# A change to a kernel

A Trainium2 kernel in raw Bass. Each change is traced through the code before it is run; then its result is given, and at the end why.

## The inputs

From the reference program:

~~~python
D_MODEL = 1024
BATCH = 1
SEQ = 256
DEPTH = 1
D_MIX = D_MODEL
CONV_CH = D_MIX // 2
CONV_WIDTH = 31
FOX_HEADS = 8
FOX_HEAD_DIM = 64
FOX_WIDTH = FOX_HEADS * FOX_HEAD_DIM
Q_BLOCK = 128
N_MEM = 256
MEM_HEADS = 4
MEM_HEAD_DIM = 128
MEM_INNER = MEM_HEADS * MEM_HEAD_DIM
D_FF = 4 * D_MODEL
EPS = 1e-6
NEG_INF = -1e30
IN_COLS = 2 * CONV_CH + 3 * FOX_WIDTH + FOX_HEADS
N_META = 16
D_MIX_2 = 2 * D_MODEL
SSD_HEAD_DIM = 64
SSD_HEADS = 24
D_SSD = SSD_HEADS * SSD_HEAD_DIM
SSD_GROUPS = 4
SSD_STATE = 128
SSD_CONV = 4
SSD_CHUNK = 128
D_XBC = D_SSD + 2 * SSD_GROUPS * SSD_STATE
D_SC = D_MIX_2 - D_SSD
SC_CONV = 3
D_IN = D_SSD + D_XBC + SSD_HEADS + 3 * D_SC
PEER_HEADS = 8
PEER_KEYS = 128
PEER_EXPERTS = PEER_KEYS * PEER_KEYS
PEER_TOPK = 16
PEER_QDIM = 256
PEER_HALF = PEER_QDIM // 2
PEER_BLOCK = 512
_drawn_inputs = setup_inputs
def setup_inputs(seed=0):
    out = dict(first_inputs(seed))
    for name, value in second_inputs(seed + 1).items():
        if name != "x":
            out[name + "_2"] = value
    return out
def setup_inputs(seed=0):
    import zlib
    import numpy as np
    out = dict(_drawn_inputs(seed))
    spreads = {}
    factors = {'conv_ln_b': 3.039, 'conv_ssd_b_2': 4.47, 'd_skip_2': 4.028, 'g_ffn_2': 3.04}
    for name, (base, spread) in spreads.items():
        noise = np.random.default_rng([zlib.crc32(name.encode()), seed]).standard_normal(out[name].shape)
        drawn = base * np.exp(spread * noise) if base else spread * noise
        out[name] = __import__('jax').numpy.asarray(drawn.astype(out[name].dtype))
    for name, factor in factors.items():
        out[name] = (out[name] * factor).astype(out[name].dtype)
    return out
~~~

## The kernel

This version passes the check below. Parts that the changes do not touch are left out, as marked.

~~~python
from contextlib import ExitStack
import numpy as np
import concourse.bass as bass
from concourse import mybir
P = 128
F32 = mybir.dt.float32
F32R = mybir.dt.float32r
U32 = mybir.dt.uint32
BF16 = mybir.dt.bfloat16
ACT = mybir.ActivationFunctionType
ALU = mybir.AluOpType
AX_X = mybir.AxisListType.X
D = 1024
KT = D // P
T = 256
TT = T // P
EPS = 1e-6
NEG = -1e30
# ... lines 19 to 22 left out
FOX_H, FOX_D = 8, 64
MEM_H, MEM_D = 4, 128
FF_CHUNKS = 4 * D // P
META = 16
SSD_H, SSD_D, SSD_G = 24, 64, 4
HG = SSD_H // SSD_G
# ... lines 29 to 75 left out
SC_TAPS_AT = (0, 2, 6, 10)
SC_GATE_AT = (12, 12, 14)
# ... lines 78 to 88 stand in the diff
class Steps:
    def __init__(self, eng, sem):
        self.eng, self.sem, self.n = eng, sem, 0
# ... lines 92 to 97 left out
def build(nc, stream, gain_cols, cols, rows, post_gains, x, mem, meta, keys_in, out, h2_spill):
    ctx = ExitStack()
    with ctx:
        def sb(name, shape, dt=F32):
            return ctx.enter_context(nc.sbuf_tensor(name, shape, dt))
        def ps(name, shape):
            return ctx.enter_context(nc.psum_tensor(name, shape, F32))
        def sem(name):
            return ctx.enter_context(nc.semaphore(name))
        raw = sb("raw", [P, SLOTS, BLK])
        wh = sb("wh", [P, SLOTS, BLK], F32R)
        wl = sb("wl", [P, SLOTS, BLK], F32R)
        x_at = (nc.sbuf_base + 31) // 32 * 32
        X = sb("X", [P, TT, D])
        xh_at = (nc.sbuf_base + 31) // 32 * 32
        xhl = sb("xhl", [P, KT, 2, TM], F32R)
        xh, xl = xhl[:, :, 0, :], xhl[:, :, 1, :]
        ident = sb("ident", [P, P])
        masks_at = (nc.sbuf_base + 31) // 32 * 32
        upper = sb("upper", [P, P])
        later = sb("later", [P, P])
        ones = sb("ones", [P, P])
        neg_half = sb("neg_half", [P, 1])
# ... lines 121 to 126 stand in the diff
        arena_at = (nc.sbuf_base + 31) // 32 * 32
        arena = sb("arena", [P, 32 * BLK])
        def at(name, shape, offset, dt=F32, base=None):
            return nc.alloc_sbuf_tensor_at(name, shape, dt, offset=(arena_at if base is None else base) + offset)
        colp = at("colp", [P, N_COLS], 0)
        rowp = at("rowp", [P, N_ROWS], 2304)
        rowg = at("rowg", [P, 3, D], 8768)
# ... lines 134 to 145 left out
        MV = at("MV", [P, TT, 512], 100384)
# ... lines 147 to 171 left out
        XDM = at("XDM", [META, D_SSD], 63104)
# ... lines 173 to 179 stand in the diff
        exs = at("exs", [P, 120], 77568)
# ... lines 181 to 209 left out
        Y = ps("Y", [P, TT, D])
        AO = ps("AO", [P, 2, 512])
        M = ps("M", [P, 2, 512])
# ... lines 213 to 218 left out
        w_used = sem("w_used")
# ... lines 220 to 223 left out
        consts = sem("consts")
# ... lines 225 to 227 left out
        norm_ss, norm_rstd, norm_scaled = sem("norm_ss"), sem("norm_rstd"), sem("norm_scaled")
        norm_turned, norm_hi, norm_lo = sem("norm_turned"), sem("norm_hi"), sem("norm_lo")
# ... lines 230 to 241 stand in the diff
        f_z, f_ln, logf, dec_done = sem("f_z"), sem("f_ln"), sem("logf"), sem("dec_done")
# ... lines 243 to 246 left out
        at_turn, at_pt, at_pv, at_hi, at_lo = (sem(n) for n in ("at_turn", "at_pt", "at_pv", "at_hi", "at_lo"))
# ... lines 248 to 251 left out
        dt_prod, dt_z, dt_ln, dt_a = sem("dt_prod"), sem("dt_z"), sem("dt_ln"), sem("dt_a")
        sc_u, sc_y, sc_hi, sc_lo = (sem(n) for n in ("sc_u", "sc_y", "sc_hi", "sc_lo"))
        tr_in, tr_out = sem("tr_in"), sem("tr_out")
# ... lines 255 to 262 stand in the diff
        grp_ss, grp_rstd, grp_y, y_turn, y_hi, y_lo = (sem(n) for n in (
            "grp_ss", "grp_rstd", "grp_y", "y_turn", "y_hi", "y_lo"))
# ... lines 265 to 272 stand in the diff
        LAST = {k: STREAM[k] + n for k, n in (("qk", 8), ("ag", 8), ("v", 4), ("mk", 4), ("mv", 4), ("wout", 8),
# ... lines 274 to 310 left out
        groups = [("first", 0, 0), ("second", 0, 0), ("second", 0, 1),
# ... lines 312 to 339 left out
        def _(sp):
            sp.dma_start(X[:, 0, :], x[:, 0, :]).then_inc(x_in[0], 16)
            sp.dma_start(X[:, 1, :], x[:, 1, :]).then_inc(x_in[1], 16)
            for s in range(SLOTS):
                sp.dma_start(raw[:, s, :], stream[AG_ORDER[s]]).then_inc(landed[s], 16)
            sp.dma_start(colp[:, :], cols).then_inc(par_in, 16)
            def first_blocks(b0):
                for s in range(SLOTS):
                    sp.wait_ge(split_lo, b0 + s - 3)
                    held = AG_ORDER[b0 + s] if b0 + s < 8 else b0 + s
                    sp.dma_start(raw[:, s, :], stream[held]).then_inc(landed[s], 16)
            first_blocks(SLOTS)
            sp.dma_start(memx[:, :, :], mem).then_inc(mem_in, 16)
            first_blocks(2 * SLOTS)
            sp.dma_start(rowp[:, :], rows.partition_broadcast(P)).then_inc(row_in, 16)
            for n in range(3):
                first_blocks((3 + n) * SLOTS)
                sp.dma_start(rowg[:, n, :], post_gains[n].partition_broadcast(P)).then_inc(rowg_in, 16)
            sp.dma_start(metax[:, :], meta).then_inc(meta_in, 16)
            def fetch(groups, first, place):
                with sp.Fori(*groups) as i:
                    for s in range(SLOTS):
                        sp.wait_ge(split_lo, i * SLOTS + (first + s - 3))
                        sp.dma_start(raw[:, s, :], stream[place(i, s)]).then_inc(landed[s], 16)
            fetch((6, STREAM["wout"] // SLOTS), 0, lambda i, s: i * SLOTS + s)
            for n in range(8):
                b = STREAM["wout"] + n
                sp.wait_ge(split_lo, b - 3)
# ... lines 368 to 375 stand in the diff
            fetch((STREAM["wout2"] // SLOTS, N_BLOCKS // SLOTS), 0, lambda i, s: i * SLOTS + s)
            sp.wait_ge(spilled, 16)
            sp.wait_ge(hid_lo, FF_CHUNKS + PAIRED + 28)
            sp.dma_start(fin_x[:, :, :], h2_spill).then_inc(fin_in, 16)
            sp.dma_start(fin_g[:, :], post_gains[3].partition_broadcast(P)).then_inc(fin_in, 16)
        @block.scalar
        def _(act):
            step = Steps(act, act_step)
            act.dma_start(gain[:, :], gain_cols).then_inc(gain_in, 16)
            def split(b0, j, i=0):
# ... lines 386 to 388 left out
                if not (type(i) is int and 4 * i + b < 4):
                    act.wait_ge(w_used, i * 4 + (b - 3))
                nc.scalar.copy(wh[:, s, :], raw[:, s, :]).then_inc(split_hi, 1)
# ... lines 392 to 394 left out
            def mem_scale():
                for k, (src, r, c) in enumerate(pieces()):
                    nc.scalar.activation(xn[0:r, k, :], src, ACT.Square,
                                         accum_out=stat[0:r, k:k + 1]).then_inc(norm_ss, 1)
                for k, (src, r, c) in enumerate(pieces()):
                    act.wait_ge(norm_rstd, k + 1)
# ... lines 401 to 409 left out
            def tile_squares(n, ready):
                q = NORMS.index(n)
                ready(0)
                nc.scalar.activation(junk[:, :], X[:, 0, :], ACT.Square, scale=D ** -0.5,
                                     accum_out=stat[:, 0:1]).then_inc(tile_ss, 1)
                act.wait_ge(tile_ss, 3 * q + 1)
                nc.scalar.activation(stat[:, 8:9], stat[:, 0:1], ACT.Sqrt, bias=eps[:, 0:1]).then_inc(tile_root, 1)
                for m, h in enumerate(HALVES):
                    ready(1 + m)
                    nc.scalar.activation(junk[:, h], X[:, 1, h], ACT.Square, scale=D ** -0.5,
                                         accum_out=stat[:, 1 + 2 * m:2 + 2 * m]).then_inc(tile_ss, 1)
                act.wait_ge(tile_ss, 3 * q + 3)
                act.wait_ge(tile_eps, q + 1)
                nc.scalar.activation(stat[:, 9:10], stat[:, 3:4], ACT.Sqrt, bias=stat[:, 11:12]).then_inc(tile_root, 1)
            def tile_high(n):
                for i in range(KT):
                    act.wait_ge(tile_turned, KT * NORMS.index(n) + i + 1)
                    nc.scalar.activation(xh[:, i, token_cols(n)], turn_bank(n, i)[:, 0:T], ACT.Copy,
                                         scale=gain[:, n * KT + i:n * KT + i + 1]).then_inc(tile_hi, 1)
            def norm(n, ready):
                tile_squares(n, ready)
# ... lines 431 to 437 stand in the diff
                    ins = nc.scalar.activation(xh[:, i, 0:META], meta_bank(i), ACT.Copy,
# ... lines 439 to 442 left out
            def evac(name, j, dest, n=T, scale=1.0, i=0, func=ACT.Copy):
                e = A_BASE[name] + j
                act.wait_ge(w_used, i * 4 + (STREAM[name] + j + 1))
                if func is ACT.Copy and type(scale) is float and scale == 1.0:
                    nc.scalar.copy(dest, AO[:, e % 2, 0:n]).then_inc(a_free, 1)
                else:
                    nc.scalar.activation(dest, AO[:, e % 2, 0:n], func, scale=scale).then_inc(a_free, 1)
# ... lines 450 to 457 left out
            def thin_copy(i, width, n):
                act.wait_ge(thin_prod, i + 1)
                nc.scalar.copy(thin_t[0:width, 0:n], M[0:width, 1, 0:n]).then_inc(thin_out, 1)
# ... lines 461 to 501 left out
            act.wait_ge(w_used, LAST["v"])
            nc.scalar.copy(V[:, :, :], Y[:, 0, :].rearrange("p (j c) -> p j c", j=TT)).then_inc(v_out, 1)
# ... lines 504 to 511 left out
            def turned_back(g):
                act.wait_ge(at_turn, g + 1)
                if g >= 2:
                    act.wait_ge(at_pv, g - 1)
                nc.scalar.copy(att_pt[:, g % 2, :], turned_bank(g)).then_inc(at_pt, 1)
            def values_high(g):
                act.wait_ge(at_pv, g + 1)
                src, dh, _ = outputs(g)
                nc.scalar.copy(dh, src).then_inc(at_hi, 1)
            for s in range(8):
                if s < FOX_GROUPS:
                    exponents(s)
                if s < 4:
                    evac("mk", s, MK[:, s, :])
# ... lines 526 to 532 stand in the diff
                split(STREAM["mk"] + 4, s)
                if 2 <= s < 7:
# ... lines 535 to 542 left out
            for c in range(CT + 1):
# ... lines 544 to 547 left out
                if c:
                    act.wait_ge(ln_silu, c)
                    nc.scalar.copy(mixh[:, c - 1, :], SQ[:, c - 1, :]).then_inc(ln_hi, 1)
# ... lines 551 to 603 left out
            def mlp(name, n, hid, act_, ah, base):
                b0 = STREAM[name]
                def hidden(s, i):
                    b = b0 if type(i) is int and i + s == 0 else b0 + 2 * s - 1
                    act.wait_ge(w_used, i * 4 + (b + 1))
                    nc.scalar.copy(hid[:, s, :], AO[:, s, T:]).then_inc(hid_part, 1)
                def high(s, i):
                    act.wait_ge(hid_prod, i * 2 + (base + s + 1))
                    nc.scalar.copy(ah[:, s, :], act_[:, s, :]).then_inc(hid_hi, 1)
# ... lines 613 to 625 left out
                for s in range(2):
                    c = 2 * i + s
                    hidden(s, i)
                    split(up_block(b0, c) + 4, 0)
                    high(s, i)
# ... lines 631 to 636 stand in the diff
            held_back("mlp")
# ... lines 638 to 648 left out
            nc.scalar.activation(dtz[0:META, 1, 0:24], dtz[0:META, 1, 0:24], ACT.Ln, bias=1.0).then_inc(dt_ln, 1)
            nc.scalar.activation(dtz[:, 1, 24:72], dtz[:, 1, 24:72], ACT.Ln, bias=1.0).then_inc(dt_ln, 1)
# ... lines 651 to 658 left out
            xbc_groups(1, 3)
# ... lines 660 to 665 stand in the diff
                c, r, _, q = turned[n]
                act.wait_ge(tr_in, n + 1)
                dst = XT[0:r, c, 512 * q:512 * q + 512] if q < 3 else BN[0:r, c, :]
                nc.scalar.copy(dst, M[0:r, n % 2, :]).then_inc(tr_out, 1)
            for j in range(12):
# ... lines 671 to 679 left out
                act.wait_ge(w_used, STREAM["z"] + 4 * g + 4)
                nc.scalar.activation(Z[:, :, 512 * g:512 * g + 512],
                                     Y[:, g % 2, :].rearrange("p (j c) -> p j c", j=TT), ACT.Silu).then_inc(z_out, 1)
            def sc_out(n):
                act.wait_ge(w_used, STREAM["sc"] + n + 1)
                nc.scalar.copy(SCX[:, SC_ORDER[n], SC_FROM:], sc_bank(n)[:, 0:TM - SC_FROM]).then_inc(a_free, 1)
            def sc_high(k):
                act.wait_ge(sc_y, k + 1)
                nc.scalar.copy(m2h[:, XS_T + k, :], SCX[:, SC_T + k, 0:T]).then_inc(sc_hi, 1)
            def decays(k):
                act.wait_ge(seg_prod, k + 1)
# ... lines 691 to 694 left out
            def squares(c, groups=range(SSD_G)):
                if c:
                    act.wait_ge(grp_rstd, c)
                for g in groups:
# ... lines 699 to 701 left out
                    nc.scalar.activation(XT[:, c + 1, GW * g:GW * g + GW], YO[c][:, GW * g:GW * g + GW], ACT.Square,
                                         accum_out=stat[:, 24 + g:25 + g]).then_inc(grp_ss, 1)
# ... lines 704 to 846 left out
            nc.scalar.activation(fin_j[:, 0, :], fin_t[:, 0, :], ACT.Square, scale=D ** -0.5,
                                 accum_out=stat[:, 4:5]).then_inc(fin_ss, 1)
            act.wait_ge(fin_ss, 1)
            nc.scalar.activation(stat[:, 12:13], stat[:, 4:5], ACT.Sqrt, bias=eps[:, 0:1]).then_inc(fin_root, 1)
            for m, h in enumerate(HALVES):
                act.wait_ge(fin_y, 2 + m)
                nc.scalar.activation(fin_j[:, 1, h], fin_t[:, 1, h], ACT.Square, scale=D ** -0.5,
                                     accum_out=stat[:, 5 + m:6 + m]).then_inc(fin_ss, 1)
# ... lines 855 to 864 left out
        def _(dve):
# ... lines 866 to 883 left out
            def inverse(c, done):
                return nc.vector.reciprocal(stat[:, c:c + 1], stat[:, c:c + 1]).then_inc(done, 1)
# ... lines 886 to 893 left out
            def tile_low(n):
                for i in range(KT):
                    dve.wait_ge(tile_hi, KT * NORMS.index(n) + i + 1)
                    nc.vector.scalar_tensor_tensor(
                        out=xl[:, i, token_cols(n)], in0=turn_bank(n, i)[:, 0:T],
                        scalar=gain[:, n * KT + i:n * KT + i + 1],
                        in1=xh[:, i, token_cols(n)].bitcast(F32), op0=ALU.mult, op1=ALU.subtract).then_inc(tile_lo, 1)
            def norm(n):
                tile_scale(n, 0)
# ... lines 903 to 909 stand in the diff
                dve.wait_ge(meta_hi, 1)
                for i in range(KT):
                    ins = nc.vector.scalar_tensor_tensor(
                        out=xl[:, i, 0:META], in0=meta_bank(i), scalar=gain[:, 4 * KT + i:4 * KT + i + 1],
                        in1=xh[:, i, 0:META].bitcast(F32), op0=ALU.mult, op1=ALU.subtract)
# ... lines 915 to 918 left out
            def col(name, k):
# ... lines 920 to 925 stand in the diff
            split(0, 0)
# ... lines 927 to 931 left out
            nc.vector.tensor_tensor(thin_l[:, :], colp[:, COL["w_f"]:COL["w_f"] + THIN], thin_h[:, :].bitcast(F32),
                                    ALU.subtract).then_inc(thin_lo, 1)
# ... lines 934 to 1162 left out
            for r, o, n in parts:
                step(nc.vector.scalar_tensor_tensor(out=dtz[0:r, 2, o:o + 24 * n], in0=dtz[0:r, 0, o:o + 24 * n],
                                                    scalar=0.0, in1=dtz[0:r, 1, o:o + 24 * n],
                                                    op0=ALU.max, op1=ALU.add))
            step.wait()
            for r, o, n in parts:
                nc.vector.scalar_tensor_tensor(
                    out=dtz[0:r, 3, o:o + 24 * n].rearrange("p (j h) -> p j h", j=n),
# ... lines 1171 to 1176 stand in the diff
                        src = XB[:, i * 4 + j, w:w + TM]
# ... lines 1178 to 1180 left out
                        if w == 0:
                            bias = colp[:, bass.ds(i * 4 + (COL["ssd_b"] + j), 1)]
                            nc.vector.tensor_scalar(dst, src, wt, bias, ALU.mult, ALU.add).then_inc(xconv, 1)
                        else:
                            dve.wait_ge(xconv, i * 16 + (4 * w + j - 3))
                            nc.vector.scalar_tensor_tensor(out=dst, in0=src, scalar=wt, in1=dst,
                                                           op0=ALU.mult, op1=ALU.add).then_inc(xconv, 1)
# ... lines 1188 to 1196 left out
            dve.wait_ge(ac_exp, 2)
# ... lines 1198 to 1203 stand in the diff
            def heads(t, o=0):
                return t[:, o:o + GW].rearrange("p (h d) -> p h d", h=HG)
            def per_head(col0, g, n=HG, w=SSD_D):
                return exs[:, col0 + HG * g:col0 + HG * g + n][:, :, None].to_broadcast([P, n, w])
            def first_state(g):
                dve.wait_ge(st_prod, g + 1)
                nc.vector.tensor_copy(ST[:, GW * g:GW * g + GW], M[:, g % 2, 0:GW]).then_inc(st_done, 1)
# ... lines 1211 to 1213 left out
            def add_state(g, decayed):
                dve.wait_ge(st_prod, SSD_G + g + 1)
                step.wait(decayed)
                nc.vector.tensor_tensor(ST[:, GW * g:GW * g + GW], ST[:, GW * g:GW * g + GW],
                                        M[:, g % 2, 0:GW], ALU.add).then_inc(st_done, 1)
# ... lines 1219 to 1261 left out
            def add_diagonal(c, p):
                dve.wait_ge(y_prod, 8 * c + (3, 6, 8)[p])
# ... lines 1264 to 1267 left out
            def skip_and_gate(p):
                c = 1
                dve.wait_ge(y_add, 3 * c + p + 1)
                dve.wait_ge(xd_done, c + 1)
                nc.vector.tensor_tensor(YO[c][:, part(p)], YO[c][:, part(p)], XT[:, c + 1, part(p)], ALU.add)\
                    .then_inc(y_skip, 1)
                dve.wait_ge(y_skip, p)
                dve.wait_ge(z_out, 3)
                nc.vector.tensor_tensor(YO[c][:, part(p)], YO[c][:, part(p)], Z[:, c, part(p)], ALU.mult)\
                    .then_inc(y_gate, 1)
# ... lines 1278 to 1284 left out
            for k in range(16):
                c, s = divmod(k, 8)
# ... lines 1287 to 1295 stand in the diff
                        decayed = decay_state(s // 2)
# ... lines 1297 to 1422 left out
            turn(nc.vector.tensor_tensor(PA[:, 1, :, :], PD[:, 3, :, :], PD[:, 0, :, :], ALU.logical_shift_right), 0.45)
# ... lines 1424 to 1430 stand in the diff
                    turn(nc.vector.tensor_tensor(eqs[:, half, :, :],
                                                 PF[:, half, j, :][:, None, :].to_broadcast([P, TOPK, HK]),
# ... lines 1433 to 1450 left out
            for j in range(TT):
                nc.vector.tensor_tensor(NAT[:, j, 2, :].rearrange("p (k h) -> p k h", h=PEER_H),
                                        BV[:, j, :, :].rearrange("p h k -> p k h"),
                                        gsum[:, 1, PEER_H * j:PEER_H * j + PEER_H][:, None, :]
                                        .to_broadcast([P, TOPK, PEER_H]), ALU.mult).then_inc(top_nat, 1)
            while turns[1] < FIRST_TURN:
# ... lines 1457 to 1463 stand in the diff
                    dve.wait_ge(g_prod, c - 1)
                nc.vector.tensor_tensor(hots[:, s, 0, :, :], numbers[:, None, :].to_broadcast([P, BATCH, KEYS]),
                                        picks[:, 1, c * BATCH:c * BATCH + BATCH][:, :, None]
                                        .to_broadcast([P, BATCH, KEYS]), ALU.is_equal).then_inc(hot2, 1)
# ... lines 1468 to 1471 left out
                ins.then_inc(hot, 1)
# ... lines 1473 to 1485 left out
            def low_part(n, s, slot):
                dve.wait_ge(hid_hi, n + (FF_CHUNKS + 1))
                nc.vector.tensor_tensor(peer_al[:, s, :], hid[:, slot, :], peer_ah[:, s, :].bitcast(F32),
                                        ALU.subtract).then_inc(hid_lo, 1)
# ... lines 1490 to 1532 left out
            nc.vector.tensor_tensor(fin_t[:, 0, :], fin_x[:, 0, :], Y[:, 0, :], ALU.add).then_inc(fin_y, 1)
            for m, h in enumerate(HALVES):
                dve.wait_ge(y_half, 2 + m)
                nc.vector.tensor_tensor(fin_t[:, 1, h], fin_x[:, 1, h], Y[:, 1, h], ALU.add).then_inc(fin_y, 1)
            for k in range(TT):
# ... lines 1538 to 1540 left out
                for h in HALVES if k else (slice(0, D),):
                    nc.vector.scalar_tensor_tensor(out=fin_x[:, k, h], in0=fin_t[:, k, h],
                                                   scalar=stat[:, 12 + k:13 + k], in1=fin_g[:, h],
                                                   op0=ALU.mult, op1=ALU.mult).then_inc(fin_y, 1)
        @block.gpsimd
        def _(pool):
            step = Steps(pool, pool_step)
            nc.gpsimd.memset(ones[:, :], 1.0).then_inc(consts, 1)
            nc.gpsimd.memset(ident[:, :], 0.0).then_inc(consts, 1)
            nc.gpsimd.memset(mask[:, :], 0.0).then_inc(consts, 1)
            nc.gpsimd.memset(neg_half[:, :], -0.5).then_inc(consts, 1)
            pool.wait_ge(consts, 4)
            nc.gpsimd.affine_select(out=ident[:, :], in_=ident[:, :], pattern=[[-1, P]], compare_op=ALU.not_equal,
                                    fill=1.0, base=0, channel_multiplier=1).then_inc(consts, 1)
            nc.gpsimd.affine_select(out=upper[:, :], in_=ones[:, :], pattern=[[1, P]], compare_op=ALU.is_ge,
                                    fill=0.0, base=0, channel_multiplier=-1).then_inc(consts, 1)
            nc.gpsimd.affine_select(out=later[:, :], in_=ones[:, :], pattern=[[-1, P]], compare_op=ALU.is_gt,
                                    fill=0.0, base=0, channel_multiplier=1).then_inc(consts, 1)
            nc.gpsimd.affine_select(out=mask[:, :], in_=mask[:, :], pattern=[[-1, P]], compare_op=ALU.is_ge,
                                    fill=-NEG, base=0, channel_multiplier=1).then_inc(consts, 1)
            def inverse_root(dst, src, n, done):
                step(nc.gpsimd.tensor_scalar(dst, src, 1.0 / n, EPS, ALU.mult, ALU.add))
                step.wait()
                nc.gpsimd.tensor_tensor(dst, dst, neg_half[0:dst.shape[0], :].to_broadcast(list(dst.shape)), ALU.pow)\
                    .then_inc(done, 1)
            def with_eps(dst, src, done):
                nc.gpsimd.tensor_scalar(stat[:, dst:dst + 1], stat[:, src:src + 1], EPS, None, ALU.add).then_inc(done, 1)
# ... lines 1568 to 1575 left out
            for k in range(TT):
                pool.wait_ge(norm_ss, k + 1)
                inverse_root(stat[:, 8 + k:9 + k], stat[:, k:k + 1], D, norm_rstd)
            pool.wait_ge(consts, 8)
            for p in range(3):
# ... lines 1581 to 1588 stand in the diff
                r, o, dst = (META, 96, XDM) if c == 0 else (P, 48, XDD)
# ... lines 1590 to 1602 stand in the diff
                                        bc(dtz[:, 2, 24 * (c + 1):24 * (c + 2)], P), ALU.mult).then_inc(xdt_done, 1)
            def skip(c):
# ... lines 1605 to 1608 left out
            def group_norm(c):
                pool.wait_ge(grp_ss, 4 * c + 4)
# ... lines 1611 to 1621 stand in the diff
            pool.wait_ge(xdt_done, 1)
            pool.wait_ge(xdd_done, 2)
# ... lines 1624 to 1628 left out
            def skip_and_gate(c, p):
                pool.wait_ge(y_add, 3 * c + p + 1)
                pool.wait_ge(xd_done, c + 1)
                step(nc.gpsimd.tensor_tensor(YO[c][:, part(p)], YO[c][:, part(p)], XT[:, c + 1, part(p)], ALU.add))
                step.wait()
# ... lines 1634 to 1643 stand in the diff
            pool.wait_ge(w_used, LAST["wout2"])
            pool.dma_start(keys[:, :, :], keys_in).then_inc(keys_land, 16)
            pool.wait_ge(x_ready, 12)
            pool.dma_start(h2_spill, X[:, :, :]).then_inc(spilled, 16)
            norm(5)
# ... lines 1649 to 1657 stand in the diff
        def _(pe):
            def mm(o, a, b, start, stop):
                return nc.tensor.matmul(o, a, b, start=start, stop=stop)
            def wide(name, j, rh, rl, n, i=0):
# ... lines 1662 to 1667 left out
                wide_products(s, e % 2, rh, rl, n).then_inc(w_used, 1)
# ... lines 1669 to 1689 left out
            def flat(s, outs, ah, al, offs, first, last, second=None):
                for j in range(len(outs)):
                    if j and second:
                        second()
                    for n, o in enumerate(offs):
                        mm(outs[j][n], ah[j], wh[:, s, o:o + 512], first, False)
                        mm(outs[j][n], ah[j], wl[:, s, o:o + 512], False, False)
                        ins = mm(outs[j][n], al[j], wh[:, s, o:o + 512], False, last)
                return ins
            Y4 = [[Y[:, j, 0:512], Y[:, j, 512:1024]] for j in range(TT)]
            def flat_stage(name, kts, ah, al, ready):
                for i, kt in enumerate(kts[:-2]):
                    b = STREAM[name] + i
                    pe.wait_ge(split_lo, b + 1)
# ... lines 1704 to 1710 stand in the diff
                pe.wait_ge(split_lo, b0 + k + 1)
# ... lines 1712 to 1719 left out
                ins.then_inc(w_used, 1)
# ... lines 1721 to 1911 left out
            def mlp(name, n, ah, al, base):
# ... lines 1913 to 1934 left out
                last_two(name, lambda k: ah[:, k, :], lambda k: al[:, k, :],
                         lambda k: pe.wait_ge(hid_lo, base + n - 1 + k))
# ... lines 1937 to 1953 left out
            pe.wait_ge(dt_a, 2)
            a1, a2, a0 = dtz[:, 3, 24:48], dtz[:, 3, 48:72], dtz[0:META, 3, 0:24]
            mm(M[:, 1, 0:24], upper[:, :], a1, True, True)
# ... lines 1957 to 1966 stand in the diff
                    return
# ... lines 1968 to 1981 left out
            def sc_wide(n):
# ... lines 1983 to 1990 left out
                wide_into(sc_bank(n)[:, 0:TM - SC_FROM], b % SLOTS, xh[:, :, SC_FROM:], xl[:, :, SC_FROM:],
                          TM - SC_FROM).then_inc(w_used, 1)
# ... lines 1993 to 2002 left out
            def tokens(c):
                return slice(META + P * c, META + P * c + P)
            def correlate(c):
                for g in range(SSD_G):
                    ins = mm(M[:, 0, P * g:P * g + P], XS[:, XS_T + g, tokens(c)], XS[:, XS_T + SSD_G + g, tokens(c)],
# ... lines 2008 to 2017 stand in the diff
                    pe.wait_ge(cb_mask, 1)
                    pe.wait_ge(st_done, 4)
# ... lines 2020 to 2249 left out
~~~

## The check

Each version is built for the chip and then run in the instruction-level simulator with its race detector on. The run must end, and the outputs must be finite and agree with the reference within bounds. A version can fail by a data race, a semaphore race, a deadlock, NaN or inf, wrong values, a read of memory that it has not written, or a refusal by the build. The simulator fills memory that was never written with NaN and refuses most reads of bytes that still belong to an earlier tile.

## Change 1, to the kernel above

~~~diff
--- before.py
+++ after.py
@@ -78,11 +78,12 @@
 SC_HIGH_AT = (13, 13, 15)
 SC_LOW_AT = (14, 14)
 DIAGONAL_AT = {4: (0, 0), 7: (0, 1), 8: (0, 2), 12: (1, 0), 14: (1, 1)}
-SKIP_AT = {7: (0, 0), 10: (0, 1), 11: (0, 2)}
 SQUARES_AT = 12
 SC_FROM = META - 2
 PART_COLS = 512
 WARM_UP, KEEP_WARM = 32, 32
+ROWS_OF = 32
+ONE_ROW, LO_ROW = 6, 10
 def turned_tiles():
     return [(c, META if c == 0 else P, 0 if c == 0 else META + P * (c - 1), q)
             for c in range(3) for q in range(4 if c < 2 else 3)]
@@ -121,6 +122,7 @@
         eps = sb("eps", [P, 4])
         gain = sb("gain", [P, GAINS * KT])
         stat = sb("stat", [P, 48])
+        row_pick = sb("row_pick", [P, LO_ROW + 2 * FOX_H + 1])
         choice_at = (nc.sbuf_base + 31) // 32 * 32
         picks = sb("picks", [P, 3, T])
         numbers = sb("numbers", [P, KEYS])
@@ -173,7 +175,10 @@
         ST = at("ST", [P, D_SSD], 102432)
         YO = (at("YO0", [P, D_SSD], 63104), at("YO1", [P, D_SSD], 108576))
         CBM = at("CBM", [P, 4, P], 98336)
-        AU = at("AU", [P, 2, 3, P], 124192)
+        RV = at("RV", [P, HG, P], 124192, F32R)
+        RS = at("RS", [P, 2, P], 26208, F32R)
+        RA = at("RA", [P, 2, P], 27232)
+        RH = at("RH", [P, 2, P], 78048, F32R)
         EE = at("EE", [P, 2, 3, P], 127264)
         MM = at("MM", [P, 2, 3, P], 73344)
         dtz = at("dtz", [P, 4, 72], 76416)
@@ -230,12 +235,12 @@
         eps_in, half_rows = sem("eps_in"), sem("half_rows")
         tile_ss, tile_eps, tile_root = sem("tile_ss"), sem("tile_eps"), sem("tile_root")
         tile_rstd, tile_scaled = sem("tile_rstd"), sem("tile_scaled")
-        meta_ss, meta_rstd, meta_scaled = sem("meta_ss"), sem("meta_rstd"), sem("meta_scaled")
+        meta_scaled = sem("meta_scaled")
         meta_turned, meta_hi, meta_lo = sem("meta_turned"), sem("meta_hi"), sem("meta_lo")
         post_eps, post_root, fin_eps, fin_root = (sem(n) for n in ("post_eps", "post_root", "fin_eps", "fin_root"))
         tile_turned, tile_hi, tile_lo = sem("tile_turned"), sem("tile_hi"), sem("tile_lo")
         first_rows = sem("first_rows")
-        v_out, f_prod, mv_out = sem("v_out"), sem("f_prod"), sem("mv_out")
+        v_out, f_prod = sem("v_out"), sem("f_prod")
         conv_pad = sem("conv_pad")
         conv_step, conv_done = sem("conv_step"), sem("conv_done")
         conv_first = sem("conv_first")
@@ -255,8 +260,10 @@
         cb_prod, cb_mask, ac_prod, ac_exp = sem("cb_prod"), sem("cb_mask"), sem("ac_prod"), sem("ac_exp")
         xdd_w, xdd_done, xdt_done, xd_done = sem("xdd_w"), sem("xdd_done"), sem("xdt_done"), sem("xd_done")
         st_prod, st_done = sem("st_prod"), sem("st_done")
-        au_done, seg_prod, seg_exp, seg_m, y_prod = (sem(n) for n in (
-            "au_done", "seg_prod", "seg_exp", "seg_m", "y_prod"))
+        picked, line_cols, line_hi, line_lo, lines_in = (sem(n) for n in (
+            "picked", "line_cols", "line_hi", "line_lo", "lines_in"))
+        seg_prod, seg_exp, seg_m, y_prod = (sem(n) for n in (
+            "seg_prod", "seg_exp", "seg_m", "y_prod"))
         off_prod, off_done = sem("off_prod"), sem("off_done")
         pool_gate = sem("pool_gate")
         y_add, y_skip, y_gate = sem("y_add"), sem("y_skip"), sem("y_gate")
@@ -265,8 +272,8 @@
         spilled, s_prod, s_out = sem("spilled"), sem("s_prod"), sem("s_out")
         top_sub, top_exp, top_nat, top_turn, top_T = (sem(n) for n in (
             "top_sub", "top_exp", "top_nat", "top_turn", "top_T"))
-        numbered, hot, g_prod, g_out = sem("numbered"), sem("hot"), sem("g_prod"), sem("g_out")
-        hot2, ranked, curve, up_part = sem("hot2"), sem("ranked"), sem("curve"), sem("up_part")
+        indexed, hot, g_prod, g_out = sem("indexed"), sem("hot"), sem("g_prod"), sem("g_out")
+        hot2, curve, up_part = sem("hot2"), sem("curve"), sem("up_part")
         g_stored, g_in = [sem(f"g_stored{s}") for s in range(2)], [sem(f"g_in{s}") for s in range(2)]
         ln_var, ln_rstd, fin_rstd = sem("ln_var"), sem("ln_rstd"), sem("fin_rstd")
         fin_in, fin_ss, fin_y, stored = sem("fin_in"), sem("fin_ss"), sem("fin_y"), sem("stored")
@@ -368,8 +375,18 @@
                 sp.dma_start(raw[:, b % SLOTS, :], stream[STREAM["wout"] + MIX_ORDER[n]])\
                     .then_inc(landed[b % SLOTS], 16)
             fetch((STREAM["mq"] // SLOTS, STREAM["z"] // SLOTS), 0, lambda i, s: i * SLOTS + s)
+            def lines():
+                sp.wait_ge(picked, 4)
+                sp.wait_ge(line_lo, 1)
+                for g in range(SSD_G):
+                    for c in range(2):
+                        for n, r in ((0, 0), (1, LO_ROW)):
+                            o, f = ROWS_OF * g + ONE_ROW + 2 * c + n, ROWS_OF * g + r
+                            sp.dma_start(RV[o:o + 1, :, :].bitcast(F32), RS[f:f + HG, c, :].bitcast(F32)).then_inc(lines_in, 16)
             for n in range(24):
                 b = STREAM["z"] + n
+                if n == 2:
+                    lines()
                 sp.wait_ge(split_lo, b - 3)
                 held = STREAM["z"] + (12 + n if n < 12 else SC_ORDER[n - 12])
                 sp.dma_start(raw[:, b % SLOTS, :], stream[held]).then_inc(landed[b % SLOTS], 16)
@@ -431,7 +448,7 @@
                 tile_high(n)
             def meta_square():
                 nc.scalar.activation(xn[0:META, 2, :], metax[:, :], ACT.Square,
-                                     accum_out=stat[0:META, 2:3]).then_inc(meta_ss, 1)
+                                     accum_out=stat[0:META, 2:3]).then_inc(norm_ss, 1)
             def meta_high():
                 act.wait_ge(meta_turned, 1)
                 for i in range(KT):
@@ -526,7 +543,7 @@
                 if s == 7:
                     values_high(s - 2)
                     act.wait_ge(w_used, LAST["mv"])
-                    nc.scalar.copy(MV[:, :, :], Y[:, 1, :].rearrange("p (j c) -> p j c", j=TT)).then_inc(mv_out, 1)
+                    nc.scalar.copy(MV[:, :, :], Y[:, 1, :].rearrange("p (j c) -> p j c", j=TT)).then_inc(v_out, 1)
                     act.wait_ge(dec_done, 3 * FOX_H)
                     act.wait_ge(ln_xc, 1)
                     nc.scalar.activation(SQ[:, :, :], CV[:, :, :], ACT.Square).then_inc(ln_sq, 1)
@@ -631,6 +648,11 @@
                     if s == 0:
                         split(b0 + 2 * c + 4, 0)
             mlp("mlp", FF_CHUNKS, mlp_hid, mlp_act, mlp_ah, 0)
+            act.wait_ge(picked, 3)
+            act.wait_ge(meta_scaled, 1)
+            act.wait_ge(at_pv, len(groups))
+            nc.scalar.activation(RV[:, :, :], row_pick[:, LO_ROW + FOX_H:LO_ROW + FOX_H + HG][:, :, None]
+                                 .to_broadcast([P, HG, P]), ACT.Copy).then_inc(picked, 1)
             meta_high()
             post(2)
             norm(4, lambda m: act.wait_ge(x_ready, 6 + m + 1))
@@ -660,6 +682,7 @@
             act.wait_ge(ac_prod, 1)
             nc.scalar.activation(exs[:, 0:96], M[:, 1, 0:96], ACT.Exp).then_inc(ac_exp, 1)
             nc.scalar.activation(exs[0:META, 96:120], M[0:META, 1, 96:120], ACT.Exp).then_inc(ac_exp, 1)
+            nc.scalar.copy(RH[:, :, :], M[:, 1, P:3 * P].rearrange("p (c l) -> p c l", c=2)).then_inc(line_hi, 1)
             xbc_groups(3, XBC_T // 4)
             turned = turned_tiles()
             def turned_out(n):
@@ -903,7 +926,7 @@
                 tile_scale(n, 1)
                 tile_low(n)
             def meta_scale():
-                dve.wait_ge(meta_rstd, 1)
+                dve.wait_ge(norm_rstd, TT + 1)
                 nc.vector.tensor_scalar(xn[0:META, 2, :], metax[:, :], stat[0:META, 10:11], None, ALU.mult)\
                     .then_inc(meta_scaled, 1)
             def meta_low():
@@ -920,6 +943,15 @@
                 return colp[:, COL[name] + k:COL[name] + k + 1]
             nc.vector.memset(eps[:, 0:1], EPS).then_inc(eps_in, 1)
             nc.vector.memset(UP[:, :, 0:CONV_W - 1], 0.0).then_inc(conv_pad, 1)
+            dve.wait_ge(consts, 5)
+            at_row = row_pick[:, 0:LO_ROW + FOX_H]
+            nc.vector.tensor_reduce(at_row, ident[:, :].rearrange("p (g r) -> p r g", r=ROWS_OF)[:, 0:LO_ROW + FOX_H, :],
+                                    AX_X, ALU.add).then_inc(picked, 1)
+            dve.wait_ge(picked, 1)
+            nc.vector.tensor_reduce(row_pick[:, LO_ROW + 2 * FOX_H:], at_row[:, LO_ROW:], AX_X, ALU.add)\
+                .then_inc(picked, 1)
+            nc.vector.tensor_tensor(row_pick[:, LO_ROW + FOX_H:LO_ROW + 2 * FOX_H], at_row[:, 0:FOX_H],
+                                    at_row[:, LO_ROW:], ALU.add).then_inc(picked, 1)
             dve.wait_ge(gain_in, 16)
             tile_scale(0, 0)
             tile_scale(0, 1)
@@ -1171,6 +1203,12 @@
                     in0=dtz[0:r, 2, o:o + 24 * n].rearrange("p (j h) -> p j h", j=n), scalar=-1.0,
                     in1=ea[0:r, None, :].to_broadcast([r, n, SSD_H]), op0=ALU.mult, op1=ALU.mult)\
                     .then_inc(dt_a, 1)
+            dve.wait_ge(dt_a, 2)
+            dve.wait_ge(line_cols, 3)
+            for r in (0, LO_ROW):
+                nc.vector.tensor_copy(
+                    RA[:, :, :].rearrange("p c (g r) -> p c g r", r=ROWS_OF)[:, :, :, r:r + HG],
+                    dtz[:, 3, 24:72].rearrange("p (c g r) -> p c g r", c=2, g=SSD_G)).then_inc(line_cols, 1)
             def conv4(i):
                 for w in range(4):
                     for j in range(4):
@@ -1198,6 +1236,11 @@
             nc.vector.tensor_tensor(exs[0:META, 96:120], exs[0:META, 96:120], dtz[0:META, 2, 0:24], ALU.mult)\
                 .then_inc(xdd_w, 1)
             nc.vector.tensor_tensor(exs[:, 48:72], exs[:, 48:72], dtz[:, 2, 24:48], ALU.mult).then_inc(xdd_w, 1)
+            dve.wait_ge(line_hi, 1)
+            nc.vector.scalar_tensor_tensor(out=RS[:, :, :], in0=RH[:, :, :].bitcast(F32),
+                                           scalar=row_pick[:, LO_ROW + 2 * FOX_H:],
+                                           in1=M[:, 1, P:3 * P].rearrange("p (c l) -> p c l", c=2),
+                                           op0=ALU.mult, op1=ALU.subtract).then_inc(line_lo, 1)
             xbc_groups(3, XBC_T // 4)
             for j in range(12):
                 split(STREAM["z"] + 4, j)
@@ -1287,9 +1330,9 @@
                 dve.wait_ge(seg_exp, k + 1)
                 if k >= 2:
                     dve.wait_ge(y_prod, k - 1)
-                nc.vector.tensor_tensor(MM[:, k % 2, :, :], EE[:, k % 2, :, :],
-                                        CBM[:, s // 2, :][:, None, :].to_broadcast([P, 3, P]), ALU.mult)\
-                    .then_inc(seg_m, 1)
+                nc.vector.scalar_tensor_tensor(out=MM[:, k % 2, :, :], in0=EE[:, k % 2, :, :], scalar=1.0,
+                                               in1=CBM[:, s // 2, :][:, None, :].to_broadcast([P, 3, P]),
+                                               op0=ALU.min, op1=ALU.mult).then_inc(seg_m, 1)
                 if s % 2:
                     from_state(c, s // 2)
                     if c == 0:
@@ -1424,7 +1467,7 @@
             step.wait()
             turn(nc.vector.tensor_copy(PF[:, :, :, :].rearrange("p n j (k h) -> p (n j) k h", h=PEER_H),
                                        PA[:, :, :, :].rearrange("p n j (h k) -> p (n j) k h", h=PEER_H)), 0.5)
-            dve.wait_ge(ranked, 1)
+            dve.wait_ge(indexed, 2)
             for j in range(TT):
                 step.wait()
                 for half in range(2):
@@ -1457,7 +1500,6 @@
                 split(P0 + 4, turns[1])
                 turns[1] += 1
             dve.wait_ge(top_T, TT)
-            dve.wait_ge(numbered, 1)
             def one_hots(c):
                 s = c % 2
                 if c >= 2:
@@ -1581,8 +1623,8 @@
                 post(p)
                 norm(2 + p)
                 if p == 0:
-                    pool.wait_ge(meta_ss, 1)
-                    inverse_root(stat[0:META, 10:11], stat[0:META, 2:3], D, meta_rstd)
+                    pool.wait_ge(norm_ss, TT + 1)
+                    inverse_root(stat[0:META, 10:11], stat[0:META, 2:3], D, norm_rstd)
             def bc(t, r, w=SSD_D):
                 return t[:, :, None].to_broadcast([r, SSD_H, w])
             def spread_xdd(c):
@@ -1590,13 +1632,6 @@
                 nc.gpsimd.tensor_tensor(dst[0:r, :].rearrange("p (h d) -> p h d", h=SSD_H),
                                         XT[0:r, c, :].rearrange("p (h d) -> p h d", h=SSD_H),
                                         bc(exs[0:r, o:o + 24], r), ALU.mult).then_inc(xdd_done, 1)
-            def decay_inputs(k):
-                c, s = divmod(k, 8)
-                if k >= 2:
-                    pool.wait_ge(seg_prod, k - 1)
-                a = dtz[:, 3, 24 * (c + 1) + 3 * s:24 * (c + 1) + 3 * s + 3]
-                nc.gpsimd.tensor_tensor(AU[:, k % 2, :, :], a[:, :, None].to_broadcast([P, 3, P]),
-                                        upper[:, None, :].to_broadcast([P, 3, P]), ALU.mult).then_inc(au_done, 1)
             def spread_xdt(c):
                 nc.gpsimd.tensor_tensor(XDT[:, c, :].rearrange("p (h d) -> p h d", h=SSD_H),
                                         XT[:, c + 1, :].rearrange("p (h d) -> p h d", h=SSD_H),
@@ -1611,11 +1646,15 @@
                 if c:
                     pool.wait_ge(grp_y, 4 * c)
                 inverse_root(stat[:, 28:32], stat[:, 24:28], GW, grp_rstd)
+            nc.gpsimd.memset(RA[:, :, :], 0.0).then_inc(line_cols, 1)
+            pool.wait_ge(line_cols, 1)
+            for c in range(2):
+                o = ONE_ROW + 2 * c
+                nc.gpsimd.memset(RA[0:1, c, :].rearrange("p (g r) -> p g r", r=ROWS_OF)[:, :, o:o + 2], 1.0)\
+                    .then_inc(line_cols, 1)
             pool.wait_ge(xdd_w, 2)
             pool.wait_ge(tr_out, 3)
             spread_xdd(0)
-            decay_inputs(0)
-            decay_inputs(1)
             pool.wait_ge(tr_out, 7)
             spread_xdt(0)
             spread_xdd(1)
@@ -1634,10 +1673,8 @@
                 pool.wait_ge(z_out, 3)
                 nc.gpsimd.tensor_tensor(YO[c][:, part(p)], YO[c][:, part(p)], Z[:, c, part(p)], ALU.mult)\
                     .then_inc(pool_gate, 1)
-            for k in range(2, 16):
-                decay_inputs(k)
-                if k in SKIP_AT:
-                    skip_and_gate(*SKIP_AT[k])
+            for p in range(3):
+                skip_and_gate(0, p)
             group_norm(0)
             skip_and_gate(1, 0)
             group_norm(1)
@@ -1649,9 +1686,9 @@
             pool.wait_ge(spilled, 16)
             pool.wait_ge(tile_scaled, 3 * len(NORMS))
             nc.gpsimd.iota(numbers[:, :], [[1, KEYS]], base=0, channel_multiplier=0,
-                           allow_small_or_imprecise_dtypes=True).then_inc(numbered, 1)
+                           allow_small_or_imprecise_dtypes=True).then_inc(indexed, 1)
             nc.gpsimd.iota(ranks[:, :, :], [[1, TOPK + 1], [0, HK]], base=0, channel_multiplier=0,
-                           allow_small_or_imprecise_dtypes=True).then_inc(ranked, 1)
+                           allow_small_or_imprecise_dtypes=True).then_inc(indexed, 1)
             pool.wait_ge(fin_ss, 2)
             with_eps(7, 5, fin_eps)
         @block.tensor
@@ -1704,7 +1741,7 @@
                     ready(i)
                     flat(b % SLOTS, Y4, [ah[:, kt, P * j:P * j + P] for j in range(TT)],
                          [al[:, kt, P * j:P * j + P] for j in range(TT)], (0, 512), i == 0, False,
-                         (lambda: pe.wait_ge(mv_out, 1)) if i == 0 else None).then_inc(w_used, 1)
+                         (lambda: pe.wait_ge(v_out, 2)) if i == 0 else None).then_inc(w_used, 1)
                 m = len(kts) - 2
                 last_two(name, lambda i: ah[:, kts[m + i], :], lambda i: al[:, kts[m + i], :], lambda i: ready(m + i))
             def half_block(b0, half, ah, al, c0, k, between=None):
@@ -1957,10 +1994,15 @@
             mm(M[:, 1, 24:48], upper[:, :], a2, True, True)
             mm(M[:, 1, 48:72], later[:, :], a1, True, True)
             mm(M[:, 1, 72:96], ones[:, :], a1, True, True)
-            mm(M[0:META, 1, 96:120], later[0:META, 0:META], a0, True, True).then_inc(ac_prod, 1)
+            mm(M[0:META, 1, 96:120], later[0:META, 0:META], a0, True, True)
+            pe.wait_ge(line_cols, 5)
+            for c in range(2):
+                ins = mm(M[:, 1, P * (c + 1):P * (c + 2)], RA[:, c, :], upper[:, :], True, True)
+            ins.then_inc(ac_prod, 1)
             xbc_groups(3, XBC_T // 4)
             pe.wait_ge(x_ready, 9)
             pe.wait_ge(ac_exp, 2)
+            pe.wait_ge(line_lo, 1)
             turned = turned_tiles()
             def turn(n):
                 if n >= len(turned):
@@ -2008,10 +2050,14 @@
                              True, True)
                 ins.then_inc(cb_prod, 1)
             def seg(k):
-                pe.wait_ge(au_done, k + 1)
+                c, s = divmod(k, 8)
                 if k:
                     pe.wait_ge(seg_exp, k)
-                mm(AO[:, 0, 0:3 * P], later[:, :], AU[:, k % 2, :, :].rearrange("p a b -> p (a b)"),
+                else:
+                    pe.wait_ge(lines_in, 16 * 4 * SSD_G)
+                r = slice(ROWS_OF * (s // 2), ROWS_OF * (s // 2) + ROWS_OF)
+                h = slice(3 * (s % 2), 3 * (s % 2) + 3)
+                mm(AO[:, 0, 0:3 * P], RS[r, c, :], RV[r, h, :].rearrange("p a b -> p (a b)"),
                    True, True).then_inc(seg_prod, 1)
             def from_state(c, g):
                 if c == 0 and g == 0:
~~~

### Trace

1. Hunks in order.
   - Constants: `SKIP_AT` goes; `ROWS_OF = 32`, `ONE_ROW, LO_ROW = 6, 10` arrive.
   - SBUF: `row_pick` [P,27]. `AU` becomes `RV` at 124192; `RS` at 26208, `RA` at 27232, `RH` at 78048.
   - Semaphores: `meta_ss`/`meta_rstd` fold into `norm_ss`/`norm_rstd`, `mv_out` into `v_out`, `numbered`/`ranked` into `indexed`. `picked`, `line_cols`, `line_hi`, `line_lo`, `lines_in` are new; `au_done` goes.
   - SP: `lines()` at n == 2. ACT: RV fill and RH copy. DVE: row_pick, RA columns, RS, and a `min` before the mask multiply.
   - Pool: `decay_inputs` is removed, RA memsets are added, skips move into one loop.
   - PE: two RA products in M bank 1, and a new `seg` with K = 32.

2. Space. RV is 6*128*4 = 3072 bytes, 124192 to 127264, exactly AU's range and ending where EE starts. RS covers 26208–27232 and RA 27232–28256. `dtz` ends at 76416+1152 = 77568, `exs` at 77568+480 = 78048, and RH runs to 79072. `rowg` ends at 8768+12288 = 21056. Other tenants of 26208–28256 and 78048–79072 are in left-out lines. `row_pick` adds only 108 bytes.

3. row_pick. `dve.wait_ge(consts, 5)`: four memsets finish before `pool.wait_ge(consts, 4)` lets Pool go on, and the fifth increment belongs to `ident`. Each Q7 core takes instructions in order and completion joins all eight, so a later select cannot count first. The reduce over g gives at_row[p,r] = 1 where p%32 == r, for r = 0..17. After `picked` 1, column 26 sums r = 10..17 and columns 18..25 hold at_row[0:8]+at_row[10:18]. The outputs do not overlap the columns read. ACT's `wait_ge(picked, 3)` sees all three, and the RV fill makes four.

4. RA. The memset counts line_cols 1 and Pool waits for it. Ones go into partition 0 at columns 32g+6,7 for c=0 and 32g+8,9 for c=1 (counts 2, 3). DVE waits 3 and `dt_a` 2, then writes r = 0..5 and 10..15 (counts 4, 5); 48 columns split as c=2, g=4, r=6. PE waits 5. Every byte has the memset beneath it, so no NaN enters.

5. The product with `upper` gives M[32g+r, l] = inclusive cumulative sum, with 1 on the marked rows since upper[0,l] = 1. Columns 128..383 plus 0..119 lie in bank 1. Could `start=True` damage earlier columns? It clears bits, not data (the Trainium skill, PSUM page), and no group accumulates. `ac_prod` now sits on the last matmul; matmuls complete in order, so it covers all seven.

6. Bank 1 readers. ACT reads after `ac_prod`: two Exps, then RH with `line_hi`. DVE reads after `line_hi`; ACT completes in queue order, so its Exps have ended. PE waits `line_lo` before the turns that reuse M. Its `xbc_groups(3, ...)` in between stood there while ACT read the bank before as well; its banks are in left-out lines, but `evac` reads AO for such wide products. DVE takes one PSUM tensor, one SBUF tensor and a pointer scalar, which is legal.

7. RS values. Normal rows: 0*RH − M = −M, rounded into F32R. Lo rows: RH − M = −(low part). One rows: −1 for the owning c, 0 for the other. RV holds 1 at r == h and r == 10+h, and rows 6..9 receive lines. For c=0: −hi_j − lo_j + (−1)(−hi_i) + (−1)(−lo_i) = cum_i − cum_j. RS rows 8,9 are zero for c=0, so the other chunk's lines drop out. Rows 16..31 are zero. For i ≥ j this equals the old sum over j<k≤i.

8. For i < j the value was 0 and is now cum_i − cum_j, positive. EE may be large, perhaps infinite. Is that fatal? `op0=ALU.min` with 1.0 precedes the multiply, and CBM's mask must already have been zero there because the old exponential was 1. Even inf becomes 1*0 = 0. Whether an exponent passes 88 depends on data not printed; this stays a residual doubt.

9. The lines. 4 groups * 2 chunks * 2 rows = 16 DMAs, 256 increments; `seg(0)` waits 16*4*4 = 256, a full total, so partial completions cannot meet it. First: o = 6, source rows 0..5. Last: g=3, c=1, n=1: o = 96+6+2+1 = 105, source 106..111. Both sides hold 768 elements; destination [1,6,128] keeps partition as dim 0, source is [6,128]. Bitcast to F32 on both sides avoids the float32r cast that only SWDGE allows. Whether the builder objects to unequal ranks is not shown.

10. Deadlock at `lines()`? By n = 2, SP has already waited `split_lo` ≥ z−2. DVE passes `line_lo` before its last xbc splits; those last two groups are 8 tiles, and splits run four ahead. `line_lo` needs only `line_hi`, which ACT issues before its own `xbc_groups(3, ...)`. PE reaches `ac_prod` after `line_cols` 5, and Pool's memsets follow norm(4) with no new wait on PE. No cycle appears.

11. RV fill. ACT waits `meta_scaled` and `at_pv` = len(groups), covering metax and attention readers. `meta_high` next needs `meta_turned`, which depends on meta scaling anyway. DMA overwrites rows 6..9 only after `picked` 4. Between then and `seg` the only printed users are these.

12. PE `seg`: r starts at 0, 32, 64, 96 with 32 rows; all legal tile rows. Different row tiles write AO bank 0, which must not overlap. `pe.wait_ge(seg_exp, k)` puts the previous evacuation between them. The free size is 384 ≤ 512.

13. Merged counters. norm_ss: Pool's mem loop uses 1 and 2, meta adds the third on the same ACT queue; norm_rstd likewise gives 3. v_out: V copy, then MV copy, both ACT, so 2 means both. indexed 2 means both iotas, and DVE waits it before `eqs`, earlier than `one_hots`; dropping the `numbered` wait is covered.

14. Pool removal. `decay_inputs` waited `seg_prod`, protecting AU only. `skip_and_gate(0, p)` still waits `y_add`, `xd_done` and `z_out`, and `group_norm(0)` follows it.

15. The printed algebra, counts and orders hold. The riskiest access is the cross-partition DMA from RS into RV, closed by `pe.wait_ge(lines_in, 16 * 4 * SSD_G)`. Remaining doubts are hidden tenants at 26208 and 78048, and an infinite EE. The forecast is a pass.

Verdict before the run: it passes the check (chance of passing: 70 in 100).

### Result

The version produced NaN or inf.

~~~text
NonfiniteError: dt.float32@AO_set:[[1024, 128], [1, 384]]_acted has 4082 nonfinite elements, 8.304850260416668%
~~~

## Trying a fix

The message counts 4082 nonfinite elements, 8.3 percent of the 128 by 384 values that likely are `decays`' Exp of `AO`. A NaN in `RS` or `RV` would spoil whole rows or columns; 4082 is no multiple of 128. In `seg`, the product over `RS` and `RV` gives cum_l - cum_m on both sides of the diagonal. For l below m that is positive, since the steps are negative, and Exp overflows past about 88. The removed `AU` product gave zero there. Step 8 raised this, but trusted `op0=ALU.min`, which comes after Exp. The exponent must be lowered before the Exp. Adding `upper` against -1024 times `later` contributes -1024(m - l) there and exactly zero elsewhere; `later` has no further printed use after `ac_prod`.

~~~diff
--- before.py
+++ after.py
@@ -378,5 +378,5 @@
             def lines():
                 sp.wait_ge(picked, 4)
-                sp.wait_ge(line_lo, 1)
+                sp.wait_ge(line_lo, 2)
                 for g in range(SSD_G):
                     for c in range(2):
@@ -1242,4 +1242,5 @@
                                            in1=M[:, 1, P:3 * P].rearrange("p (c l) -> p c l", c=2),
                                            op0=ALU.mult, op1=ALU.subtract).then_inc(line_lo, 1)
+            nc.vector.tensor_scalar(later[:, :], later[:, :], -1024.0, None, ALU.mult).then_inc(line_lo, 1)
             xbc_groups(3, XBC_T // 4)
             for j in range(12):
@@ -2003,5 +2004,5 @@
             pe.wait_ge(x_ready, 9)
             pe.wait_ge(ac_exp, 2)
-            pe.wait_ge(line_lo, 1)
+            pe.wait_ge(line_lo, 2)
             turned = turned_tiles()
             def turn(n):
@@ -2059,5 +2060,9 @@
                 h = slice(3 * (s % 2), 3 * (s % 2) + 3)
                 mm(AO[:, 0, 0:3 * P], RS[r, c, :], RV[r, h, :].rearrange("p a b -> p (a b)"),
-                   True, True).then_inc(seg_prod, 1)
+                   True, False).then_inc(picked, 1)
+                pe.wait_ge(picked, k + 5)
+                for n in range(3):
+                    ins = mm(AO[:, 0, P * n:P * n + P], upper[:, :], later[:, :], False, n == 2)
+                ins.then_inc(seg_prod, 1)
             def from_state(c, g):
                 if c == 0 and g == 0:
~~~

Exponents below the diagonal become far negative and Exp gives zero; the kept ones gain an exact zero. `picked` stands at 4 before `seg(0)`, since `lines_in` follows SP's wait for 4, so k + 5 names the product just issued. No semaphore or SBUF is added. The risks are a left-out later reader of `later` and a refusal of mixed F32R and F32 accumulation. Both look unlikely. Chance of passing: 77 in 100.

The patched version passed the check.

The run confirms that no nonfinite value is left and that values and races pass; the patched version was not run on a chip. The patch cures the fault, since the argument itself falls before Exp. `seg` is no longer one product over 32 partitions: a PE wait and three products over all 128 partitions follow each `RS` product. SP's `sp.wait_ge(line_lo, 2)` orders more than `lines()` needs, as the DMAs read only `RS`. The wait on `picked` was not tested alone. `op0=ALU.min` is no longer needed against an infinite factor. The lines of `decays` after its wait are left out, so that they take the Exp of `AO` is read from the message, from `seg_exp` and from the effect of the patch.

## Why change 1 failed

The deciding rule is the stated check: a version fails by NaN or inf, and here that reaches an intermediate result, the activation's output, before DVE's `op0=ALU.min` runs. Before the change the factor `upper[:, None, :]` in `decay_inputs`, multiplied against `later` in `seg`, kept the masked arguments at 0. On a chip, by the code, min(inf, 1) times a masked 0 is 0, so likely only the checker objects; no chip run is shown.

The trace in hindsight. Step 8 went wrong. It worked out the positive exponent for i < j, then closed it with "Even inf becomes 1*0 = 0". That is right for `MM`, but it assumed that only the final value counts.

The step left the size as "data not printed". The printed code gave warning: in a chunk of 128 tokens cum_0 − cum_127 spans 127 steps, so an average size of 0.70 per step passes 88. The `min` with 1.0 matters on the masked side only for an infinite Exp result, since a finite one times the masked 0 is 0 anyway.

Step 15 kept "an infinite EE" as a doubt but ranked the line DMA as the riskiest access. The RS and RV algebra of step 7, the 256 increments of step 9 and the sizes of step 2 recount correctly, and the patched version passes with all three as they were.

To carry over. When a masked product before an Exp is replaced by a difference of running sums, bound the argument on the masked side too. A clamp after the Exp comes too late where the check refuses inf in intermediate results.
